# A change to a kernel

A Trainium2 kernel in Tile. Each change is traced through the code before it is run; then its result is given, and at the end why.

## The inputs

From the reference program:

~~~python
D_MODEL = 1024
BATCH = 1
SEQ = 512
DEPTH = 2
HEAD_DIM = 64
N_HEADS_A = D_MODEL // (2 * HEAD_DIM)
N_HEADS_B = D_MODEL // (2 * HEAD_DIM)
N_KV_B = N_HEADS_B // 4
N_HEADS_C = D_MODEL // HEAD_DIM
WINDOW_B = 128
DILATION_PAIRS = ((128, 1), (512, 4), (2048, 16))
BLOCK = 128
D_FF = 4 * D_MODEL
EPS = 1e-6
EVEN_IN_WIDTH = 3 * N_HEADS_A * HEAD_DIM + N_HEADS_B * HEAD_DIM + 2 * N_KV_B * HEAD_DIM
EVEN_MIX_WIDTH = (N_HEADS_A + N_HEADS_B) * HEAD_DIM
ODD_IN_WIDTH = 3 * N_HEADS_C * HEAD_DIM + N_HEADS_C
ODD_MIX_WIDTH = N_HEADS_C * HEAD_DIM
kernel_name = "hybrid_dilated_swa_sink_fox_sqrelu"
_drawn_inputs = setup_inputs
def setup_inputs(seed: int = 0) -> dict:
    key = jax.random.key(seed)
    ks = jax.random.split(key, 18)
    n_even = (DEPTH + 1) // 2
    n_odd = DEPTH // 2
    d = D_MODEL
    def nrm(k, shape, fan_in):
        return jax.random.normal(k, shape, jnp.float32) * fan_in ** -0.5
    def gain(k, shape):
        return 1.0 + 0.02 * jax.random.normal(k, shape, jnp.float32)
    return {
        "x": jax.random.normal(ks[0], (BATCH, SEQ, d), jnp.float32),
        "g_mix": gain(ks[1], (DEPTH, d)),
        "g_mlp": gain(ks[2], (DEPTH, d)),
        "w_in_even": nrm(ks[3], (n_even, d, EVEN_IN_WIDTH), d),
        "a_q_gain": gain(ks[4], (n_even, HEAD_DIM)),
        "a_k_gain": gain(ks[5], (n_even, HEAD_DIM)),
        "b_q_gain": gain(ks[6], (n_even, HEAD_DIM)),
        "b_k_gain": gain(ks[7], (n_even, HEAD_DIM)),
        "b_sinks": 0.5 * jax.random.normal(ks[8], (n_even, N_HEADS_B), jnp.float32),
        "w_out_even": nrm(ks[9], (n_even, EVEN_MIX_WIDTH, d), EVEN_MIX_WIDTH),
        "w_in_odd": nrm(ks[10], (n_odd, d, ODD_IN_WIDTH), d),
        "b_forget": jax.random.uniform(ks[11], (n_odd, N_HEADS_C), jnp.float32, 2.0, 6.0),
        "c_q_gain": gain(ks[12], (n_odd, HEAD_DIM)),
        "c_k_gain": gain(ks[13], (n_odd, HEAD_DIM)),
        "w_out_odd": nrm(ks[14], (n_odd, ODD_MIX_WIDTH, d), ODD_MIX_WIDTH),
        "w_up": nrm(ks[15], (DEPTH, d, D_FF), d),
        "w_down": nrm(ks[16], (DEPTH, D_FF, d), D_FF),
    }
def setup_inputs(seed=0):
    import zlib
    import numpy as np
    out = dict(_drawn_inputs(seed))
    spreads = {}
    factors = {'g_mix': 4.632,
     'a_q_gain': 8.0,
     'a_k_gain': 8.0,
     'b_q_gain': 8.0,
     'b_k_gain': 8.0,
     'c_q_gain': 8.0,
     'c_k_gain': 8.0,
     'b_sinks': 64.0}
    for name, (base, spread) in spreads.items():
        noise = np.random.default_rng([zlib.crc32(name.encode()), seed]).standard_normal(out[name].shape)
        drawn = base * np.exp(spread * noise) if base else spread * noise
        out[name] = __import__('jax').numpy.asarray(drawn.astype(out[name].dtype))
    for name, factor in factors.items():
        out[name] = (out[name] * factor).astype(out[name].dtype)
    return out
~~~

## The kernel

This version passes the check below. Parts that the changes do not touch are left out, as marked.

~~~python
from contextlib import ExitStack
import numpy as np
import concourse.bass as bass
import concourse.tile as tile
from concourse import mybir
from concourse.masks import make_identity
F32 = mybir.dt.float32
F32R = mybir.dt.float32r
BF16 = mybir.dt.bfloat16
I32 = mybir.dt.int32
AF = mybir.ActivationFunctionType
OP = mybir.AluOpType
AX = mybir.AxisListType
PSUM = bass.MemoryType.PSUM
P = 128
S = 512
D = 1024
DC = D // P
NT = S // P
FF = 4096
HD = 64
EPS = 1e-6
BIG = 1e30
HA = 8
HC = 16
RAW = 4
NHI = 7
NLO = 7
PAT_OP = (('pool', 'pool'), ('pool', 'dve'), ('pool', 'dve'), ('act', 'pool'))
SQ = (4, 4, 5, 5, 6, 6, 7, 7, 10)
R = 6
PAT_START = (('act', 'dve'), ('act', 'dve'))
WARM = 24
PSC = 'ggga'
GRAIN = 4
PRE = 0
STARTPIN = 4
JPIN = 1
PEPIN = True
XL = ((0, 0, 256), (0, 256, 512), (1, 0, 512), (1, 0, 0))
SQP = 5
SENG_W = 'vvvv'
FIN15 = (0, 0, 1, 3, 5)
REST = 11
UNP = True
LD1 = 6
PRE0 = 3
LS = 2
FIN = (0, 0, 1, 1, 2)
FIND = (0, 3, 7, 12, 17)
SCALE = (12, 14, 16, 18)
FIN12 = (0, 5)
RPL = 22
SC3 = (1, 3, 5, 7)
STATS = 3
PINS = 'pgva'
TENG = 'vvvv'
BANKS = {'pA': 4, 'pB': 4}
SKEW = 200
LAGS = (1, 1, 1)
PAT_MLP = (("act", "dve"),)
PAT_ATT = (('pool', 'dve'), ('pool', 'pool'))
YLO = 'dve'
SSQ = "vector"
def trunk(ctx, tc, x, g_mix, g_mlp, w_in_even, a_q_gain, a_k_gain, b_q_gain, b_k_gain, b_sinks,
# ... lines 66 to 68 left out
    consts = ctx.enter_context(tc.tile_pool(name="consts", bufs=1))
    small = ctx.enter_context(tc.tile_pool(name="small", bufs=2))
    act = ctx.enter_context(tc.tile_pool(name="act", bufs=14))
    wp = ctx.enter_context(tc.tile_pool(name="wp", bufs=3))
    ps = ctx.enter_context(tc.tile_pool(name="ps", bufs=1, space=PSUM))
    dram = ctx.enter_context(tc.tile_pool(name="dram", bufs=1, space=bass.MemoryType.DRAM))
    def bank(tag, name):
        return ps.tile([P, 512], F32, tag=tag, bufs=BANKS[tag], name=name)
    def slot(name):
        return act.tile([P, 2, 512], F32R, tag="act", name=name)
    def acc_slot(name):
        return act.tile([P, 2, 512], F32, tag="acc", bufs=4, name=name)
    ident = consts.tile([P, P], F32, name="ident")
    make_identity(nc, ident)
    identb = consts.tile([P, P], BF16, name="identb")
    nc.vector.tensor_copy(identb, ident)
    ones = consts.tile([P, P], F32, name="ones")
    nc.vector.memset(ones, 1.0)
    warm = consts.tile([P, 1], F32, name="warm")
    nc.scalar.activation(warm, ones[:, :1], AF.Exp)
    gcol = consts.tile([P, 40], F32, name="gcol")
    gg = consts.tile([P, 3], F32, name="gg")
    nsink = consts.tile([P, HA], F32, name="nsink")
    bfor = consts.tile([P, HC], F32, name="bfor")
    maskb = consts.tile([P, P], BF16, name="maskb")
# ... lines 94 to 96 left out
    xsp = dram.tile([DC // 2, P, 2, 512], F32, name="xsp")
    csp = dram.tile([HC, S], F32, name="csp")
    rcol = consts.tile([P, NT], F32, name="rcol")
    ecol = consts.tile([P, NT], F32, name="ecol")
    cnt = {"hi": 0, "start": STARTPIN}
    def rsqrt_small(dst, v):
        n = v.shape[2]
        y, t1 = (small.tile([P, NT * 8], F32, tag=f"rsq{i}", name="rsq")[:, :NT * n]
                 .rearrange("p (t h) -> p t h", h=n) for i in range(2))
        b = small.tile([P, NT * 8], I32, tag="rsqb", name="rsqb")[:, :NT * n].rearrange("p (t h) -> p t h", h=n)
        nc.vector.tensor_scalar(b, v.bitcast(I32), 1, None, op0=OP.logical_shift_right)
        nc.vector.tensor_scalar(y.bitcast(I32), b, -1.0, float(0x5f3759df), op0=OP.mult, op1=OP.add)
        for k in range(3):
            nc.vector.scalar_tensor_tensor(t1, v, -0.5, y, op0=OP.mult, op1=OP.mult)
            nc.vector.tensor_mul(t1, t1, y)
            nc.vector.scalar_tensor_tensor(dst if k == 2 else y, t1, 1.5, y, op0=OP.add, op1=OP.mult)
    def col_stats(ms):
        v = small.tile([P, NT], F32, tag="msv", name="msv")
        nc.vector.tensor_scalar(v, ms, 1.0 / D, EPS, op0=OP.mult, op1=OP.add)
        nc.vector.tensor_scalar_mul(ecol, v, EPS)
        rsqrt_small(rcol.unsqueeze(2), v.unsqueeze(2))
    def in_order(m):
        if cnt["start"]:
            tc.keep_in_program_order(m)
    def split(dst_h, dst_l, src, eng, lo="dve"):
        if eng == "act":
            in_order(nc.scalar.copy(dst_h, src))
        elif eng == "pool":
            nc.gpsimd.tensor_scalar(dst_h, src, 1.0, 1.0, op0=OP.mult, op1=OP.mult)
        else:
            nc.vector.tensor_copy(dst_h, src)
        in_order((nc.gpsimd if lo == "pool" else nc.vector).tensor_sub(dst_l, src, dst_h.bitcast(F32)))
    def scale_split(dst_h, dst_l, src, g):
        in_order(nc.scalar.activation(dst_h, src, AF.Copy, scale=g))
        in_order(nc.vector.scalar_tensor_tensor(dst_l, src, g, dst_h.bitcast(F32), op0=OP.mult, op1=OP.subtract))
    def mm3(o, wh, wl, xh, xl, start, stop, pin=False, more=False):
        m = nc.tensor.matmul(o, wh, xh, start=start, stop=False, skip_group_check=more)
        if pin:
            tc.keep_in_program_order(m)
        nc.tensor.matmul(o, wl, xh, start=False, stop=False, skip_group_check=more)
        nc.tensor.matmul(o, wh, xl, start=False, stop=stop, skip_group_check=more)
    def parts(src, eng):
        shape = list(src.shape)
        hi = wp.tile(shape, F32R, tag="whi", bufs=NHI, name="whi")
        lo = wp.tile(shape, F32R, tag="wlo", bufs=NLO, name="wlo")
        split(hi, lo, src, *eng)
        return hi, lo
    def load_w(srcs, w, kw, pat):
        raw = wp.tile([P, kw, w], F32, tag="wraw", bufs=RAW, name="wraw")
        for k, c, src in srcs:
            n, m = src.shape
            nc.sync.dma_start(raw[:, k:k + n // P, c:c + m], src.rearrange("(k p) c -> p k c", p=P))
        m = max(512 // w, 1)
        res = []
        for k in range(0, kw, m):
            cnt["hi"] += 1
            hi, lo = parts(raw[:, k:min(k + m, kw)], pat[cnt["hi"] % len(pat)])
            res += [(hi[:, j], lo[:, j]) for j in range(min(m, kw - k))]
        return res
    def layer_attention(li, hT, w_in, w_out, stats=None):
        with ExitStack() as c2:
            ap = c2.enter_context(tc.tile_pool(name=f"att{li}", bufs=1, reuse_waits="tile"))
            if li == 0:
                dist = ap.tile([P, 512], mybir.dt.float16, tag="dist", name="dist")
                lt = ap.tile([P, 512], F32, tag="lt", name="lt")
                lb = ap.tile([P, 256], BF16, tag="lb", name="lb")
            vset = [ap.tile([P, NT, 4, P], F32R, tag=f"v{i}", name=f"v{i}") for i in range(2)]
            p3 = ap.tile([P, 2, 512], F32R, tag="PT3", name="PT3")
            nc.gpsimd.memset(p3[:, :, 256:384].bitcast(F32), 0.0)
            def project(cols, use, pat=PAT_ATT, ahead=False):
                n = sum(b - a for a, b in cols)
                outs = [bank("pA", f"pj{t}") for t in range(NT)]
                pairs = 0
                kw = 4 if n == 256 else 2
                w = 1024 // kw if n <= 512 and n in (256, 512) else n
                for k0 in range(0, DC, kw):
                    srcs, o = [], 0
                    for a, b in cols:
                        srcs.append((0, o, w_in[k0 * P:(k0 + kw) * P, a:b]))
                        o += b - a
                    ws = load_w(srcs, w, kw, pat)
                    if ahead:
                        yield 0
                    last = k0 + kw == DC
                    for m in range(NT if last else kw):
                        for k, t in ([(k0 + kk, m) for kk in range(kw)] if last else [(k0 + m, t) for t in range(NT)]):
                            kk = k - k0
                            o = outs[t][:, :n]
                            ts = slice(t * P, (t + 1) * P)
                            xh, xl = hT[k][:, 0, ts], hT[k][:, 1, ts]
                            hi, lo = ws[kk]
                            nc.tensor.matmul(o, xh, hi[:, :n], start=k == 0, stop=False)
                            nc.tensor.matmul(o, xh, lo[:, :n], start=False, stop=False)
                            nc.tensor.matmul(o, xl, hi[:, :n], start=False, stop=k == DC - 1)
                            pairs += 1
                            if pairs % GRAIN == 0:
                                yield GRAIN / 32 * n
                use(outs)
                yield 0
            def norm_heads(outs, nh, sq_tag="sq", sq_bufs=1 + li):
                w = nh * HD
                qk = [ap.tile([P, 2, 512], F32, tag="qk", bufs=4, name="qk") for _ in range(2)]
                ss = small.tile([P, NT, 8], F32, tag="ss", name="ss")
                for t in range(NT):
                    q = qk[t // 2][:, t % 2, :w]
                    nc.scalar.copy(q, outs[t][:, :w])
                    sq = ap.tile([P, 512], F32, tag=sq_tag, bufs=sq_bufs, name="sq")
                    nc.scalar.activation(sq[:, :w], outs[t][:, :w], AF.Square)
                    nc.vector.reduce_sum(ss[:, t, :nh], sq[:, :w].rearrange("p (h d) -> p h d", d=HD), axis=AX.X)
                v = small.tile([P, NT, 8], F32, tag="ssv", name="ssv")
                nc.vector.scalar_tensor_tensor(v[:, :, :nh], ss[:, :, :nh], 1.0 / HD,
                                               ecol.unsqueeze(2).to_broadcast([P, NT, nh]), op0=OP.mult, op1=OP.add)
                rs = small.tile([P, NT, 8], F32, tag="rs", name="rs")
                rsqrt_small(rs[:, :, :nh], v[:, :, :nh])
                for t in range(NT):
                    q = qk[t // 2][:, t % 2, :w].rearrange("p (h d) -> p h d", d=HD)
                    nc.vector.tensor_mul(q, q, rs[:, t, :nh].unsqueeze(2).to_broadcast([P, nh, HD]))
                return qk
            def head_T(qk, off):
                pt = bank("pB", "qkT")
                for t in range(NT):
                    nc.tensor.transpose(pt[:, t * P:(t + 1) * P], qk[t // 2][:, t % 2, off:off + P], ident)
                return pt
            def prep_q(qk, off):
                pt = head_T(qk, off)
                both = act.tile([P, 2, 512], F32R, tag="acc", bufs=4, name="qs")
                nc.scalar.copy(both[:, 0], pt)
                nc.vector.tensor_sub(both[:, 1], pt, both[:, 0].bitcast(F32))
                q = ap.tile([P, 2, 512], F32R, tag="Q", bufs=2, name="Q")
                for h in range(2):
                    r = slice(h * HD, (h + 1) * HD)
                    r2 = slice((1 - h) * HD, (2 - h) * HD)
                    nc.sync.dma_start(q[r, h].bitcast(F32), both[r, 0].bitcast(F32))
                    nc.sync.dma_start(q[r2, h].bitcast(F32), both[r, 1].bitcast(F32))
                return q
            def prep_k(qk, off, g):
                pt = head_T(qk, off)
                both = act.tile([P, 2, 512], F32R, tag="acc", bufs=4, name="ks")
                scale_split(both[:, 0], both[:, 1], pt, g)
                ks = []
                for h in range(2):
                    k = ap.tile([P, 2, 512], F32R, tag="K", bufs=3, name="K")
                    r = slice(h * HD, (h + 1) * HD)
                    for r2 in (r, slice((1 - h) * HD, (2 - h) * HD)):
                        nc.sync.dma_start(k[r2].bitcast(F32), both[r].bitcast(F32))
                    ks.append(k)
                return ks
            def prep_v(outs, off, nh, i):
                V = vset[i % 2]
                for t in range(NT):
                    src = outs[t][:, off:off + nh * HD].rearrange("p (h d) -> p h d", d=HD)
                    scale_split(V[:, t, :nh, :HD], V[:, t, :nh, HD:], src, rcol[:, t:t + 1])
                return V
            def scores(q, k, j, kind, h, pr):
                bias = ap.tile([P, 512], F32, tag="bias", bufs=2, name="bias")
                if kind == "a":
                    nc.vector.scalar_tensor_tensor(bias, dist, -8.0 * float(slopes[HA + h]), lt, op0=OP.mult, op1=OP.add)
                elif kind == "b":
                    nc.vector.scalar_tensor_tensor(bias[:, :256], dist[:, 256:], -8.0 * float(slopes[h]), lb,
                                                   op0=OP.mult, op1=OP.add)
                else:
                    nc.sync.dma_start(bias, csp[h:h + 1, :].to_broadcast([P, S]))
                negm = small.tile([P, NT], F32, tag="negm", name="negm")
                den = small.tile([P, NT], F32, tag="den", name="den")
                rden = small.tile([P, NT], F32, tag="rden", name="rden")
                ps_ = []
                for i in range(NT):
                    qs = q[:, j, i * P:(i + 1) * P]
                    s = bank("pB", "S")
                    if kind == "b":
                        k0 = max(i - 1, 0) * P
                        n, nv = 256, (P if i == 0 else 256)
                    else:
                        k0 = 0
                        nv = (i + 1) * P
                        n = max(nv, 256)
                    nc.tensor.matmul(s[:, :n], qs, k[:, 0, k0:k0 + n], start=True, stop=False)
                    nc.tensor.matmul(s[:, :n], qs, k[:, 1, k0:k0 + n], start=False, stop=kind != "c")
                    if kind == "c":
                        nc.tensor.matmul(s[:, i * P:(i + 1) * P], identb, maskb, start=False, stop=True)
                        b = bias[:, :nv]
                    elif kind == "a":
                        b = bias[:, 384 - i * P:512]
                    else:
                        b = bias[:, 256 - nv:256]
                    p = ap.tile([P, (i + 1) * P + (4 if i < 2 else 0)], F32, tag=f"P{i}", bufs=2, name="P")
                    ne = nv
                    if kind == "b":
                        nc.gpsimd.tensor_copy(p[:, nv:nv + 1], nsink[:, h:h + 1])
                        ne = nv + 1
                    nc.vector.tensor_tensor_reduce(
                        out=p[:, :nv], in0=s[:, :nv], in1=b, op0=OP.add, op1=OP.min, scale=-0.125,
                        scalar=nsink[:, h:h + 1] if kind == "b" else 3e38, accum_out=negm[:, i:i + 1])
                    nc.scalar.activation(p[:, :ne], p[:, :ne], AF.Exp, scale=-1.0, bias=negm[:, i:i + 1],
                                         accum_out=den[:, i:i + 1])
                    pr.append(p)
                    ps_.append(p[:, :nv])
                    if i >= 2:
                        i0 = 0 if i == 2 else 3
                        nc.vector.reciprocal(rden[:, i0:i + 1], den[:, i0:i + 1])
                        for n in range(i0, i + 1):
                            if PSC[n] == "a":
                                nc.scalar.activation(ps_[n], ps_[n], AF.Copy, scale=rden[:, n:n + 1])
                            else:
                                nc.gpsimd.tensor_scalar(ps_[n], ps_[n], rden[:, n:n + 1], 1.0, op0=OP.mult, op1=OP.mult)
                    yield
            def values(pr, kind, V, vs, yf, j):
                pts = []
                for c in range(NT):
# ... lines 306 to 312 left out
                    if c < 2:
                        d = ap.tile([P, 2, 512 - c * P], F32R, tag=f"PT{c}", bufs=1, name="PT")
# ... lines 315 to 327 left out
                for n_, c in enumerate((0, 2, 1, 3) if kind == "b" else (0, 1, 2, 3)):
                    rhs, cols = pts[c]
                    for part in range(2):
                        nc.tensor.matmul(po[:, cols], V[:, c, vs], rhs[:, part], start=n_ == 0 and part == 0,
                                         stop=n_ == 3 and part == 1, skip_group_check=True)
                r = slice(j * HD, (j + 1) * HD)
                nc.scalar.copy(yf[r], po[HD:])
                nc.vector.tensor_add(yf[r], po[:HD], yf[r])
                yield
            ys = [None] * 8
            def head_values(prev):
                if prev is None:
                    return
                pr, kind, V, vs, yf, j, n = prev
                yield from values(pr, kind, V, vs, yf, j)
                if j:
                    y = slot(f"y{li}_{n}")
                    ys[n] = y
                    split(y[:, 0], y[:, 1], yf, "act", YLO)
            last_head = [None]
            pair = []
            def attend(get, koff, V, vslot, kind, h0, np_, y0, then=None):
                for p_ in range(np_):
                    q, kk = pair.pop(0) if pair else get(p_)
                    yf = ap.tile([P, 512], F32, tag="yf", bufs=1, name="yf")
                    yield
                    for j in range(2):
                        h = h0 + 2 * p_ + j
                        pr = []
                        old = head_values(last_head[0])
                        for i, _ in enumerate(scores(q, kk[j], j, kind, h, pr)):
                            yield
                            if j and i == PRE and p_ + 1 < np_:
                                pair.append(get(p_ + 1))
                            elif j and i == PRE and then is not None and then[0] in st:
                                pair.append(then[1](0))
                            if i >= LAGS["abc".index(kind)] and next(old, 0) is None:
                                yield
                        for _ in old:
                            yield
                        last_head[0] = (pr, kind, V(), vslot(2 * p_ + j), yf, j, y0 + p_)
            def last_values():
                for _ in head_values(last_head[0]):
                    yield
                last_head[0] = None
            def chain(*gens):
                for g in gens:
                    yield from g
            def run(att, dense, points):
                a = d = 0
                while att is not None:
                    (a0, d0), (a1, d1) = next((p, q) for p, q in zip(points, points[1:]) if a < q[0] or q is points[-1])
                    if dense is not None and d < d0 + (d1 - d0) * (a - a0) / (a1 - a0):
                        c = next(dense, None)
                        if c is None:
                            dense = None
                        else:
                            d += c
                    elif next(att, "end") == "end":
                        att = None
                    else:
                        a += 1
                if dense is not None:
                    for _ in dense:
                        pass
            accs = []
            def out_weights(pairs, c0):
                np_ = len(pairs)
                w = 1024 // np_
                runs, k = [], 0
                while k < np_:
                    m = k
                    while m + 1 < np_ and pairs[m + 1] == pairs[m] + 1:
                        m += 1
                    runs.append((k, 0, w_out[pairs[k] * P:(pairs[m] + 1) * P, c0 * P:c0 * P + w]))
                    k = m + 1
                return load_w(runs, w, np_, PAT_OP)
            def out_part(pairs, first, finish=None, tiles=None):
                np_ = len(pairs)
                w = 1024 // np_
                tiles = tiles or {}
                for c in range(DC):
                    c0, e = c // (w // P) * (w // P), c % (w // P)
                    if c0 not in tiles:
                        tiles[c0] = out_weights(pairs, c0)
                    ws = tiles[c0]
                    cw = slice(e * P, (e + 1) * P)
                    if first and c % 2 == 0:
                        xl = wp.tile([P, 2, 512], F32, tag="wraw", bufs=RAW, name="xl")
                        nc.sync.dma_start(xl, xsp[c // 2])
                        accs.append(acc_slot(f"acc{li}_{c // 2}"))
                    o = bank("pA", "op")
                    for kk, n in enumerate(pairs):
                        mm3(o, ws[kk][0][:, cw], ws[kk][1][:, cw], ys[n][:, 0], ys[n][:, 1], kk == 0, kk == np_ - 1)
                    a = accs[c // 2][:, c % 2]
                    nc.vector.tensor_add(a, o, xl[:, c % 2] if first else a)
                    if finish is not None:
                        finish(c, a)
                    yield 32 * np_
            tiles = {}
            st = {}
            def v_use(g, i):
                def use(outs):
                    st["v", g] = prep_v(outs, 0, 4, i)
                return use
            def qk_use(key, nh, *sq):
                def use(outs):
                    st["qk", key] = norm_heads(outs, nh, *sq)
                return use
            def all_of(gen):
                for _ in gen:
                    pass
            if li == 0:
                def qk_a(g):
                    return project([(g * 256, g * 256 + 256), (512 + g * 256, 512 + g * 256 + 256)], qk_use(g, 8),
                                   *((PAT_START, True) if g == 0 else ()))
                def v_a(g):
                    return project([(1024 + g * 256, 1024 + g * 256 + 256)], v_use(g, 0), PAT_START if g == 0 else PAT_ATT)
                def get_a(g, p_):
                    qk = st["qk", g]
                    return prep_q(qk, p_ * P), prep_k(qk, 256 + p_ * P, gg[:, 0:1])
                def att_a(g, then=None):
                    return attend(lambda p_: get_a(g, p_), 256, lambda: st["v", g], lambda j: j, "a", 4 * g, 2, 2 * g, then)
                def kv_b():
                    def use(outs):
                        st["v", 3] = prep_v(outs, P, 2, 1)
                        st["k", "b"] = norm_heads(outs, 2)
                    return project([(2048, 2304)], use, PAT_START)
                def get_b(p_):
                    if p_ == 0:
                        st["kb"] = prep_k(st["k", "b"], 0, gg[:, 1:2])
                    k = st["kb"][p_ // 2]
                    return prep_q(st["qk", "b"], p_ * P), [k, k]
                def att_b(then):
                    return attend(get_b, 0, lambda: st["v", 3], lambda j: j // 4, "b", 0, 4, 4, then)
                tables, first, qk0 = make_tables(ap, dist, lt, lb), start(ap, hT), qk_a(0)
                next(tables)
                for i, n in enumerate((1, 1 + 8 // GRAIN, 1 + 8 // GRAIN, 1 + 8 // GRAIN)):
                    cnt["start"] = i < STARTPIN
                    next(first)
                    for _ in range(n):
                        next(qk0)
                    if i == 0:
                        next(tables)
                cnt["start"] = False
                for _ in range(8 // GRAIN):
                    next(qk0)
                next(first)
                all_of(qk0)
                all_of(v_a(0))
                run(chain(att_a(0, (("qk", "b"), get_b)), att_b((("qk", 1), lambda p_: get_a(1, p_))), att_a(1), last_values()),
                    chain(kv_b(), project([(1536, 2048)], qk_use("b", 8)), qk_a(1), v_a(1),
                          out_part([0, 1, 4, 5], True), out_part([6, 7], False)),
                    [(0, SKEW / 2), (33, 768 + SKEW), (109, 1536 + SKEW), (152, 2930)])
                last = [2, 3]
            else:
                def qk_c(g):
                    return project([(g * 256, g * 256 + 256), (1024 + g * 256, 1024 + g * 256 + 256)], qk_use(g, 8))
                def v_c(g):
                    return project([(2048 + g * 256, 2048 + g * 256 + 256)], v_use(g, g))
                def vf_c():
                    def use(outs):
                        forget(ap, outs)
                        v_use(0, 0)(outs)
                    return project([(2048, 2304), (3072, 3088)], use, PAT_START)
                def get_c(g, p_):
                    qk = st["qk", g]
                    return prep_q(qk, p_ * P), prep_k(qk, 256 + p_ * P, gg[:, 2:3])
                def att_c(g):
                    return attend(lambda p_: get_c(g, p_), 256, lambda: st["v", g], lambda j: j, "c", 4 * g, 2, 2 * g,
                                  (("qk", g + 1), lambda p_: get_c(g + 1, p_)) if g < 3 else None)
                g = vf_c()
                for _ in range(STATS):
                    next(g)
                stats()
                all_of(g)
                all_of(qk_c(0))
                run(chain(*[att_c(g) for g in range(4)], last_values()),
                    chain(*[f(g) for g in range(1, 4) for f in (qk_c, v_c)],
                          out_part([0, 1, 2, 3], True), out_part([4, 5], False)),
                    [(0, SKEW / 2), (33, 768 + SKEW), (71, 1536 + SKEW), (109, 2304 + SKEW), (152, 3700)])
                last = [6, 7]
            def finish(f):
                all_of(out_part(last, False, f, tiles))
            return accs, finish
    def squares(c, a, ssum, pool, on_pool=0):
        if c == 0:
            nc.scalar.activation(ssum, a, AF.Square)
        else:
            sq = pool.tile([P, 512], F32, tag="b", bufs=2, name="sqx")
            nc.scalar.activation(sq, a, AF.Square)
            (nc.gpsimd if c < on_pool else nc.vector).tensor_add(ssum, ssum, sq)
    def token_sums(ssum, pin=False):
        pc = bank("pB", "pc")
        for t in range(NT):
            m = nc.tensor.matmul(pc[:, t:t + 1], ssum[:, t * P:(t + 1) * P], ones[:, :1], start=True, stop=True)
            if pin:
                tc.keep_in_program_order(m)
        return pc[:, :NT]
    def start(ap, hT):
        xt = [acc_slot(f"x{i}") for i in range(4)]
        def load_x(half, a, b):
            for i in range(2):
                nc.sync.dma_start(xt[2 * half + i][:, :, a:b],
                                  x[0, i * 256:(i + 1) * 256, half * 512 + a:half * 512 + b]
                                  .rearrange("(t p) d -> p t d", p=P))
        def gains(rows, n, o):
            pg = bank("pA", "pg")
            nc.tensor.transpose(pg[:, :n], rows[:n, :], ident[:n, :n])
            in_order(nc.vector.tensor_copy(gcol[:, o:o + n], pg[:, :n]))
        def chunk(c):
# ... lines 539 to 547 left out
            def spill():
                if c % 2 == 0:
                    xs.append(ap.tile([P, 2, 512], F32, tag="qk", bufs=4, name="xs"))
                nc.scalar.copy(xs[-1][:, c % 2], pt)
                if c % 2:
                    nc.gpsimd.dma_start(xsp[c // 2], xs[-1])
            return spill
        w = bank("pA", "warm")
        for _ in range(WARM):
            nc.tensor.matmul(w[:, :P], identb, identb, start=True, stop=True)
        xs, todo = [], []
        ms = small.tile([P, 2, NT], F32, tag="ms0", name="ms0")
        rows = ap.tile([P, P], F32, tag="P0", bufs=2, name="rows")
        nc.sync.dma_start(rows[:16], g_mix.rearrange("l (c p) -> (l c) p", p=P))
        for pair, (half, a, b) in enumerate(XL):
# ... lines 563 to 572 left out
            if pair % 2:
                half = pair // 2
                for t in range(NT):
                    junk = ap.tile([P, 512], F32, tag="sq", bufs=1, name="junk")
# ... lines 577 to 580 left out
        rows = ap.tile([P, P], F32, tag="P0", bufs=2, name="rows")
# ... lines 582 to 585 left out
        sink = small.tile([P, HA], F32, tag="sink", name="sink")
# ... lines 587 to 594 left out
    def make_tables(ap, dist, lt, lb):
        def scratch(dt, tag, name):
            return ap.tile([P, 512], dt, tag=tag, bufs=2, name=name)
# ... lines 598 to 620 left out
    def forget(ap, outs):
        z = ap.tile([P, NT, HC], F32, tag="fz", name="fz")
# ... lines 623 to 628 left out
        e = ap.tile([HC, S], F32, tag="bias", bufs=2, name="fe")
# ... lines 630 to 632 left out
        lf = ap.tile([HC, S], F32, tag="bias", bufs=2, name="lf")
        nc.vector.scalar_tensor_tensor(lf, pz[:HC], 0.0, e, op0=OP.min, op1=OP.subtract)
        nc.vector.tensor_scalar_mul(lf, lf, -8.0)
        one = ap.tile([HC, S], F32, tag="sq", bufs=2, name="one")
        nc.vector.memset(one, 1.0)
        cc = ap.tile([HC, S], F32, tag="yf", bufs=1, name="cc")
        nc.vector.tensor_tensor_scan(cc, one, lf, 0.0, op0=OP.mult, op1=OP.add)
        nc.scalar.dma_start(csp, cc)
    def mlp(li, accs, attention_end, last):
        with ExitStack() as c2:
            mp = c2.enter_context(tc.tile_pool(name=f"mlp{li}", bufs=1, reuse_waits="tile"))
            ssum = consts.tile([P, 512], F32, tag="ssum", name="ssum")
            xin = mp.tile([P, 2, DC, 512], F32R, tag="xin", name="xin")
            pinned = [False]
            def pin(flag, m):
                if flag in PINS and (pinned[0] or not UNP):
                    tc.keep_in_program_order(m)
            def vec(m):
                pin("v", m)
            def sca(m):
                pin("a", m)
            def pool(m):
                pin("g", m)
            late = []
            def halves(dst_h, dst_l, src):
                sca(nc.scalar.copy(dst_h, src))
                late.append(lambda: vec(nc.vector.tensor_sub(dst_l, src, dst_h.bitcast(F32))))
            def catch_up():
                fs = list(late)
                late.clear()
                for f in fs:
                    f()
            def finish(c, a):
                scale_split(xin[:, 0, c], xin[:, 1, c], a, gcol[:, 16 + 8 * li + c:17 + 8 * li + c])
                if c == LD1:
                    load(1)
                catch_up()
            def t_sums(b, t):
                b11, b12, b21, b22 = (b[:, i // 2, i % 2 * 256:i % 2 * 256 + 256] for i in range(4))
                t1, t3, t2, t4 = (t[:, i // 2, i % 2 * 256:i % 2 * 256 + 256] for i in range(4))
                for e, (o, x, y) in zip(TENG, ((t1, b12, b11), (t3, b22, b12), (t2, b22, t1), (t4, b21, t2))):
                    if e == "v":
                        vec(nc.vector.tensor_sub(o, x, y))
                    else:
                        pool(nc.gpsimd.tensor_sub(o, x, y))
            def mean_squares():
                if last:
                    vec(nc.vector.tensor_scalar(r2col, token_sums(ssum, True), 1.0 / D, EPS, op0=OP.mult, op1=OP.add))
                    vec(nc.vector.reciprocal(r2col, r2col))
                    return
                pr = bank("pB", "r2")
                tc.keep_in_program_order(nc.tensor.matmul(pr, ones, ssum, start=True, stop=True))
                vec(nc.vector.tensor_scalar(ssum, pr, 1.0 / D, EPS, op0=OP.mult, op1=OP.add))
            def scale(a, eng="g"):
                if eng == "v":
                    vec(nc.vector.tensor_mul(a, a, ssum))
                else:
                    pool(nc.gpsimd.tensor_mul(a, a, ssum))
            def scale_residual(dp, eng="gg"):
                for e in range(2):
                    scale(accs[dp][:, e], eng[e])
            r2col = small.tile([P, NT], F32, tag="r2col", name="r2col")
# ... lines 695 to 708 left out
            NP = len(pos)
            raws, sums, ready, res, store = {}, {}, {}, {}, {}
            wd = w_down[li].rearrange("(u e p) c -> e p u c", e=2, p=P)
            def load(j):
                if j in raws or j >= len(items) or items[j][0] == "T":
                    return
                it = items[j]
                raws[j] = [wp.tile([P, 4, 256], F32, tag="wraw", bufs=RAW, name="wraw") for _ in range(2)]
                for h in range(2):
                    if it[0] != "U":
                        src = wd[h, :, 4 * it[1]:4 * it[1] + 4, it[2] * 256:it[2] * 256 + 256]
                    else:
                        src = w_up[li, h * 512:(h + 1) * 512, it[1] * 256:it[1] * 256 + 256].rearrange(
                            "(k p) c -> p k c", p=P)
                    nc.sync.dma_start(raws[j][h], src)
            LOADS = {-2: 11, -1: 21, 0: 22, 6: 12, 16: 220}
            def load_t(n):
                for j, it in enumerate(items):
# ... lines 727 to 730 left out
                    for kp in range(2):
                        if q in (11, 12, 220):
                            r = wp.tile([P, 2, 512], F32, tag="wraw", bufs=RAW, name="wraw")
                        else:
                            r = mp.tile([P, 2, 512], F32, tag="mraw", bufs=4, name="mraw")
# ... lines 736 to 753 left out
            def quarter(j, q):
                return raws[j][q % 10 - 1][:, :, (q // 10 - 1) * P:(q // 10) * P]
            def ws(j, i):
# ... lines 757 to 760 left out
                s = sums[j, i] = mp.tile([P, 4, P], F32, tag=f"s{i}", bufs=1, name="s")
# ... lines 762 to 769 left out
            ORDER = ((11, "b11", "X"), (1, "t1", "Z"), (2, "t2", "Y"), (4, "b22", "Z"), (3, "t3", "Y"), (12, "b21", "X"),
                     (22, "t4", "Y"))
            def early(n):
                if n < NP:
                    j, p = pos[n]
                    load(j)
                    load_t(n)
                    if items[j][0] == "D" and ORDER[p][0] < 10:
                        ws(j, ORDER[p][0])
            def prep(n):
# ... lines 780 to 782 left out
                if items[j][0] == "T":
                    i = {1: 22, 2: 22, 3: 21, 4: 22, 22: 220}.get(ORDER[p // 4][0], ORDER[p // 4][0])
                    hi = wp.tile([P, 512], F32R, tag="whi", bufs=NHI, name="whi")
                    lo = wp.tile([P, 512], F32R, tag="wlo", bufs=NLO, name="wlo")
# ... lines 787 to 794 left out
                hi = wp.tile([P, 4, P], F32R, tag="whi", bufs=NHI, name="whi")
                lo = wp.tile([P, 4, P], F32R, tag="wlo", bufs=NLO, name="wlo")
                halves(hi, lo, src)
                ready[n] = hi, lo
            def up(j, p, hi, lo):
                if p % 2 == 0:
                    res[j, p] = bank(("pA", "pB")[items[j][1] % 2 if last else j % 2], "up")
                o = res[j, p - p % 2]
                for k in range(4):
                    x = xin[:, :, 4 * (p % 2) + k]
                    mm3(o, hi[:, k], lo[:, k], x[:, 0], x[:, 1], p % 2 == 0 and k == 0, bool(p % 2 and k == 3),
                        "p" in PINS and k == 0 and pinned[0])
            def up_end(j, p):
                if p == 0:
                    res[j] = mp.tile([P, 2, 512], F32, tag="u", bufs=2, name="u")
                if p % 2:
                    sca(nc.scalar.activation(res[j][:, p // 2], res[j, p - 1], AF.Relu))
            def direct(j, p, hi, lo):
                if p % 2 == 0:
                    res[j, p] = bank(("pA", "pB")[j % 2], "dn")
                o = res[j, p - p % 2]
                for k in range(4):
                    v = store[12 + k, p % 2]
                    mm3(o, hi[:, k], lo[:, k], v[:, 0], v[:, 1], p % 2 == 0 and k == 0, bool(p % 2 and k == 3), k == 0)
            def direct_end(j, p):
# ... lines 820 to 824 left out
                if c == 0:
                    res["ssum2"] = consts.tile([P, 512], F32, tag="ssum", name="ssum2")
# ... lines 827 to 863 left out
                def block(b, k, hi, lo):
                    s = store[4 * items[j][1] + k][name]
                    o = res[j, bk][b]
                    sh, sl = (s(part)[:, b * P:(b + 1) * P] for part in range(2))
                    m = nc.tensor.matmul(o, sh, hi, start=new and k == 0, stop=False, skip_group_check=not new)
                    pin("p", m)
                    nc.tensor.matmul(o, sh, lo, start=False, stop=False, skip_group_check=not new)
                    nc.tensor.matmul(o, sl, hi, start=False, stop=k == 3, skip_group_check=not new)
# ... lines 872 to 896 left out
            def rest_T(n):
                e, t, b = n // 4, n // 2 % 2, n % 2
                if b == 0:
                    pool_, tag, bufs = {(0, 0): (act, "act", 14), (0, 1): (mp, "rest", 1)}.get((e, t), (act, "acc", 4))
                    rest[e, t] = pool_.tile([P, 2, 512], F32, tag=tag, bufs=bufs, name="rest")
                m = 2 * t + b
                pt = bank("pB", "rT")
                for c in range(4):
                    pin("p", nc.tensor.transpose(pt[:, c * P:(c + 1) * P],
                                                 accs[2 * e + c // 2][:, c % 2, m * P:(m + 1) * P], ident))
                sca(nc.scalar.copy(rest[e, t][:, b], pt))
            def mm_half(o, wh, wl, b, start, stop, pin_, more):
                m = nc.tensor.matmul(o, wh, b(0), start=start, stop=False, skip_group_check=more)
                if pin_:
                    pin("p", m)
                nc.tensor.matmul(o, wl, b(0), start=False, stop=False, skip_group_check=more)
                nc.tensor.matmul(o, wh, b(1), start=False, stop=stop, skip_group_check=more)
            def combine(j, p):
                i, _, bk = ORDER[p]
                o = res[j, bk]
                a = accs[items[j][2]]
                if i == 11:
                    sca(nc.scalar.copy(res[j, "Y"], o))
                else:
                    e, t = {2: (0, 1), 1: (1, 1), 3: (1, 1), 12: (0, 0), 22: (1, 0), 4: (0, 1)}[i]
                    x = a[:, e, t * 256:t * 256 + 256]
                    vec(nc.vector.tensor_add(x, o, x))
            def unit_end(j):
                u = items[j][1]
                v = res[j]
                def square():
                    for e in range(2):
                        sca(nc.scalar.activation(v[:, e], v[:, e], AF.Square))
                def whole(e):
                    s = slot("s") if u < 15 else mp.tile([P, 2, 512], F32R, tag="t24", bufs=2, name="s")
                    halves(s[:, 0], s[:, 1], v[:, e])
                    store[u, e] = s
                def part(e):
                    sca(nc.scalar.activation(v[:, e], v[:, e], AF.Square))
                    scale(v[:, e], "v")
                    whole(e)
                    if u == 15:
                        catch_up()
                if not last and u >= 12:
                    return [lambda: part(0), lambda: part(1)]
                def tsum():
                    t = res[j, "t"] = mp.tile([P, 2, 512], F32, tag="t", bufs=1, name="t")
                    t_sums(v, t)
                def b_part():
                    s = mp.tile([P, 2, 256], F32R, tag="b11", bufs=5, name="b11")
                    halves(s[:, 0], s[:, 1], v[:, 0, :256])
                    s2 = slot("b2")
                    halves(s2[:, 0], s2[:, 1], v[:, 1])
                    store[u] = {"b11": lambda part: s[:, part], "b21": lambda part: s2[:, part, :256],
                                "b22": lambda part: s2[:, part, 256:]}
                def t_part(i):
                    if i and u % 4 == 0 and u:
                        s = mp.tile([P, 2, 512], F32R, tag="t24", bufs=2, name="t24")
                    else:
                        s = slot("t13" if i == 0 else "t24")
                    halves(s[:, 0], s[:, 1], res[j, "t"][:, i])
                    for n, o in ((("t1", 0), ("t3", 256)), (("t2", 0), ("t4", 256)))[i]:
                        store[u][n] = lambda part, o=o: s[:, part, o:o + 256]
# ... lines 960 to 963 left out
            def at(n, f):
                todo.setdefault(n, []).append(f)
            def plan(j):
                if items[j][0] != "U":
                    return
                u = items[j][1]
                n0 = first[j + 1]
                if not last and u >= 12:
                    offs = FIN12 if u == 12 else (0, 1)
                else:
                    offs = FIN15 if u == 15 else FIND if u % 4 == 0 and u else FIN
                for i, f in enumerate(unit_end(j)):
                    at(n0 + offs[i], f)
            class sq_pool:
                @staticmethod
                def tile(shape, dt, tag=None, bufs=None, name=None):
                    return mp.tile([P, 512], F32, tag="sq", bufs=2, name=name)
# ... lines 981 to 986 left out
            else:
# ... lines 988 to 990 left out
                at(RPL, lambda: vec(nc.vector.reciprocal(ssum, ssum)))
            def end(n):
                if n < 0:
                    return
                j, p = pos[n]
                {"U": up_end, "D": combine, "E": direct_end, "T": combine_t}[items[j][0]](j, p)
                if not last and items[j] == ("U", 15):
                    if p % 2:
                        unit_end(j)[p // 2]()
                elif n + 1 == NP or pos[n + 1][0] != j:
                    plan(j)
# ... lines 1002 to 1034 left out
    accs, end = layer_attention(0, [], w_in_even[0], w_out_even[0])
    hT, stats = mlp(0, accs, end, False)
    accs, end = layer_attention(1, hT, w_in_odd[0], w_out_odd[0], stats)
    mlp(1, accs, end, True)
_INS = ["x", "g_mix", "g_mlp", "w_in_even", "a_q_gain", "a_k_gain", "b_q_gain", "b_k_gain", "b_sinks",
        "w_out_even", "w_in_odd", "b_forget", "c_q_gain", "c_k_gain", "w_out_odd", "w_up", "w_down"]
def kernel(**inputs):
# ... lines 1042 to 1045 left out
    for name in _INS:
        a = np.ascontiguousarray(inputs[name])
        arrays[f"in_{name}"] = a
        args.append(nc.dram_tensor(f"in_{name}", a.shape, mybir.dt.from_np(a.dtype), kind="ExternalInput").ap())
    o = nc.dram_tensor("out_0", (1, S, D), F32, kind="ExternalOutput").ap()
# ... lines 1051 to 1056 left out
~~~

## The check

Each version is built for the chip and then run in the instruction-level simulator with its race detector on. The run must end, and the outputs must be finite and agree with the reference within bounds. A version can fail by a data race, a semaphore race, a deadlock, NaN or inf, wrong values, a read of memory that it has not written, or a refusal by the build. The simulator fills memory that was never written with NaN and refuses most reads of bytes that still belong to an earlier tile. Tile gives a tile its slot at its first write; tiles of one tag take their slots in the order in which the code first writes them, while other ready work may be reordered; a deadlock over slots is found when the kernel is built.

## Change 1, to the kernel above

~~~diff
--- before.py
+++ after.py
@@ -1,4 +1,4 @@
-from contextlib import ExitStack
+from contextlib import ExitStack, contextmanager
 import numpy as np
 import concourse.bass as bass
 import concourse.tile as tile
@@ -34,6 +34,8 @@
 PSC = 'ggga'
 GRAIN = 4
 PRE = 0
+LATER = 0
+LATER_PAIR = 0
 STARTPIN = 4
 JPIN = 1
 PEPIN = True
@@ -98,6 +100,11 @@
     csp = dram.tile([HC, S], F32, name="csp")
     rcol = consts.tile([P, NT], F32, name="rcol")
     ecol = consts.tile([P, NT], F32, name="ecol")
+    @contextmanager
+    def later(n):
+        tc.cur_priority += n
+        yield
+        tc.cur_priority -= n
     cnt = {"hi": 0, "start": STARTPIN}
     def rsqrt_small(dst, v):
         n = v.shape[2]
@@ -193,24 +200,30 @@
                                 yield GRAIN / 32 * n
                 use(outs)
                 yield 0
-            def norm_heads(outs, nh, sq_tag="sq", sq_bufs=1 + li):
+            def norm_heads(outs, nh):
                 w = nh * HD
-                qk = [ap.tile([P, 2, 512], F32, tag="qk", bufs=4, name="qk") for _ in range(2)]
+                if nh > 2:
+                    qk = [ap.tile([P, 2, 512], F32, tag="qk", bufs=4, name="qk") for _ in range(2)]
+                else:
+                    qk = act.tile([P, 2, 512], F32, tag="acc", bufs=4, name="kb")
+                    qk = [qk[:, i].rearrange("p (t c) -> p t c", t=2) for i in range(2)]
                 ss = small.tile([P, NT, 8], F32, tag="ss", name="ss")
                 for t in range(NT):
-                    q = qk[t // 2][:, t % 2, :w]
-                    nc.scalar.copy(q, outs[t][:, :w])
-                    sq = ap.tile([P, 512], F32, tag=sq_tag, bufs=sq_bufs, name="sq")
-                    nc.scalar.activation(sq[:, :w], outs[t][:, :w], AF.Square)
-                    nc.vector.reduce_sum(ss[:, t, :nh], sq[:, :w].rearrange("p (h d) -> p h d", d=HD), axis=AX.X)
-                v = small.tile([P, NT, 8], F32, tag="ssv", name="ssv")
-                nc.vector.scalar_tensor_tensor(v[:, :, :nh], ss[:, :, :nh], 1.0 / HD,
-                                               ecol.unsqueeze(2).to_broadcast([P, NT, nh]), op0=OP.mult, op1=OP.add)
-                rs = small.tile([P, NT, 8], F32, tag="rs", name="rs")
-                rsqrt_small(rs[:, :, :nh], v[:, :, :nh])
-                for t in range(NT):
-                    q = qk[t // 2][:, t % 2, :w].rearrange("p (h d) -> p h d", d=HD)
-                    nc.vector.tensor_mul(q, q, rs[:, t, :nh].unsqueeze(2).to_broadcast([P, nh, HD]))
+                    nc.scalar.copy(qk[t // 2][:, t % 2, :w], outs[t][:, :w])
+                with later(LATER):
+                    for t in range(NT):
+                        q = qk[t // 2][:, t % 2, :w]
+                        sq = ap.tile([P, 512], F32, tag="sq", bufs=1 + li, name="sq")
+                        nc.scalar.activation(sq[:, :w], q, AF.Square)
+                        nc.vector.reduce_sum(ss[:, t, :nh], sq[:, :w].rearrange("p (h d) -> p h d", d=HD), axis=AX.X)
+                    v = small.tile([P, NT, 8], F32, tag="ssv", name="ssv")
+                    nc.vector.scalar_tensor_tensor(v[:, :, :nh], ss[:, :, :nh], 1.0 / HD,
+                                                   ecol.unsqueeze(2).to_broadcast([P, NT, nh]), op0=OP.mult, op1=OP.add)
+                    rs = small.tile([P, NT, 8], F32, tag="rs", name="rs")
+                    rsqrt_small(rs[:, :, :nh], v[:, :, :nh])
+                    for t in range(NT):
+                        q = qk[t // 2][:, t % 2, :w].rearrange("p (h d) -> p h d", d=HD)
+                        nc.vector.tensor_mul(q, q, rs[:, t, :nh].unsqueeze(2).to_broadcast([P, nh, HD]))
                 return qk
             def head_T(qk, off):
                 pt = bank("pB", "qkT")
@@ -358,9 +371,11 @@
                         for i, _ in enumerate(scores(q, kk[j], j, kind, h, pr)):
                             yield
                             if j and i == PRE and p_ + 1 < np_:
-                                pair.append(get(p_ + 1))
+                                with later(LATER_PAIR):
+                                    pair.append(get(p_ + 1))
                             elif j and i == PRE and then is not None and then[0] in st:
-                                pair.append(then[1](0))
+                                with later(LATER_PAIR):
+                                    pair.append(then[1](0))
                             if i >= LAGS["abc".index(kind)] and next(old, 0) is None:
                                 yield
                         for _ in old:
@@ -378,12 +393,13 @@
                 while att is not None:
                     (a0, d0), (a1, d1) = next((p, q) for p, q in zip(points, points[1:]) if a < q[0] or q is points[-1])
                     if dense is not None and d < d0 + (d1 - d0) * (a - a0) / (a1 - a0):
-                        c = next(dense, None)
-                        if c is None:
+                        c = next(dense, "end")
+                        if c == "end":
                             dense = None
-                        else:
+                        elif c is not None:
                             d += c
-                    elif next(att, "end") == "end":
+                            continue
+                    if next(att, "end") == "end":
                         att = None
                     else:
                         a += 1
@@ -406,6 +422,8 @@
                 np_ = len(pairs)
                 w = 1024 // np_
                 tiles = tiles or {}
+                while any(ys[n] is None for n in pairs):
+                    yield None
                 for c in range(DC):
                     c0, e = c // (w // P) * (w // P), c % (w // P)
                     if c0 not in tiles:
@@ -423,7 +441,7 @@
                     nc.vector.tensor_add(a, o, xl[:, c % 2] if first else a)
                     if finish is not None:
                         finish(c, a)
-                    yield 32 * np_
+                    yield 16 * np_
             tiles = {}
             st = {}
             def v_use(g, i):
@@ -478,7 +496,7 @@
                 run(chain(att_a(0, (("qk", "b"), get_b)), att_b((("qk", 1), lambda p_: get_a(1, p_))), att_a(1), last_values()),
                     chain(kv_b(), project([(1536, 2048)], qk_use("b", 8)), qk_a(1), v_a(1),
                           out_part([0, 1, 4, 5], True), out_part([6, 7], False)),
-                    [(0, SKEW / 2), (33, 768 + SKEW), (109, 1536 + SKEW), (152, 2930)])
+                    [(0, SKEW), (33, 768 + SKEW), (109, 1536 + SKEW), (152, 2304)])
                 last = [2, 3]
             else:
                 def qk_c(g):
@@ -505,7 +523,7 @@
                 run(chain(*[att_c(g) for g in range(4)], last_values()),
                     chain(*[f(g) for g in range(1, 4) for f in (qk_c, v_c)],
                           out_part([0, 1, 2, 3], True), out_part([4, 5], False)),
-                    [(0, SKEW / 2), (33, 768 + SKEW), (71, 1536 + SKEW), (109, 2304 + SKEW), (152, 3700)])
+                    [(0, SKEW), (33, 768 + SKEW), (71, 1536 + SKEW), (109, 2304 + SKEW), (152, 3072)])
                 last = [6, 7]
             def finish(f):
                 all_of(out_part(last, False, f, tiles))
~~~

### Trace

1. The diff, hunk by hunk.
- Import of `contextmanager`; constants `LATER = 0` and `LATER_PAIR = 0`.
- `later(n)`: adds and subtracts `n` on `tc.cur_priority`; touches no memory.
- `norm_heads`: loses its sq arguments; for `nh` = 2 the copy goes to one [P,2,512] tile of tag "acc" (bufs 4) instead of two of tag "qk"; Square reads the SBUF copy instead of the PSUM bank.
- `attend`: the two prefetches sit in `later`.
- `run`: handles a yielded `None`; when dense waits or ends, attention steps in the same turn.
- `out_part`: yields `None` until every `ys` it needs exists; each `c` now costs 16·np_ instead of 32·np_.
- The points of both `run` calls: first value 200 instead of 100, last 2304 and 3072.

2. Does the 2-head view address the right bytes? `qk[:, i].rearrange("p (t c) -> p t c", t=2)` makes [P,2,256] of 512 columns. Here w = 2·64 = 128, so `qk[t // 2][:, t % 2, :w]` writes columns 0..127 or 256..383 of half t // 2. The only reader outside `norm_heads` is `prep_k(st["k", "b"], 0, ...)`, whose `head_T` reads `off:off + P` = 0..127 at the same indices. Every byte read was written by `nc.scalar.copy(qk[t // 2][:, t % 2, :w], outs[t][:, :w])`. The comprehension reads the tile before the name `qk` is rebound. The columns never written are never read.

3. Are the statistics unchanged? The copy runs for all four t, then Square reads q, then `reduce_sum` fills `ss[:, t, :nh]`, and only the last loop multiplies q in place. The square sees unscaled fp32 values, the same as PSUM held. The 1-buffer "sq" tile is rotated by a reader that comes earlier in code than the next write. The operands are SBUF on ScalarE and VectorE, both legal. `qk_use(key, nh, *sq)` passes no extra argument at any printed call, so the shorter signature fits.

4. How many attention steps are there? A pair yields once, then each head yields 4 times from `scores` and, by the count implied by the points, 5 times from the previous head's values. That is 19 per pair, minus 5 for the first head: 2 pairs give 33, att_b adds 76 = 109, att_a(1) adds 38 = 147, and `last_values` adds 5 = 152. The constants 33, 109, 152 agree, as do 33, 71, 109, 152 in layer 1.

5. When does kb hold its "acc" slot? In layer 0, kv_b costs 8·32 = 256, so its `use` runs once the target 200 + 23.27·a exceeds 256, at a = 3. The holders just before it are qs and ks of `get_a(0, 0)`. Next come qs and ks of `get_a(0, 1)`, after a = 6. kb is last read at the head of `get_b(0)`: `st["kb"] = prep_k(...)` transposes it before asking for another "acc" tile. With kb holding one slot, three remain for qs and ks, whose readers are DMAs right behind. Even under strict rotation, the fourth tile after kb is the qs of `get_b(0)`, behind kb's reader. No cycle.

6. Does the new pace alter where `get_b(0)` is called? The check runs after step 25 (14 for pair 0, then 1 + 9 + 1). There the target is 200 + 581.8 = 781.8, above 256 + 512 = 768, so ("qk","b") is in `st` and the prefetch fires. Formerly 100 + 657.6 = 757.6 did not reach it. This prefetch is new, so its slots matter. "K" has 3: pair 1 holds two, the first new tile takes the third, and the second waits for pair 1's j = 0 tile, whose matmuls are earlier in code. "Q" has 2, and the older q belongs to a finished pair. V for kind b was set at a = 3. Closed by program order.

7. The accumulators are the dangerous holders: `accs.append(acc_slot(...))` takes all 4 "acc" slots until after the attention. Could a later qs or ks find none? Dense before `out_part` costs 256 + 512 + 512 + 256 = 1536. Between a = 33 and 109 the target is 968 + 10.1·(a − 33), passing 1536 at a = 90. With np_ = 4 a `c` costs 64: c = 2 needs target above 1664, at a = 102; c = 4 above 1792, at a = 114 (slope now 568/43 = 13.2); c = 6 above 1920, at a = 123. The last attention requests are qs and ks of `get_a(1, 1)`, after step 109 + 1 + 9 + 1 = 120. Three accumulators are held then and one slot is free.

8. Is one slot enough? qs takes it; its readers are a copy, a subtract and four DMAs into Q, whose other holder is the current pair. ks then takes it, read by DMAs into K, whose second tile waits for the j = 0 tile of the current pair, already scored in code. The fourth accumulator at a = 123 follows ks. Every wait points to earlier code. The margin is three attention steps, but the schedule is fixed at trace time.

9. Layer 1: dense before `out_part` is 3·768 = 2304. Slope 20.2 from (71, 1736) passes 2304 at a = 100; c = 2 lands at 106, c = 4 at 114, c = 6 at 123. `get_c(3, 1)` again falls after 120: three held, one free. The same close holds.

10. Does the earlier pace overwrite V or qk in code before a read? Layer 0: `v_a(1)` rewrites vset[0] at a = 90; att_a(0)'s last values end near 43. Layer 1: v_c(2) at a = 62 against 43, and v_c(3) at a = 100 against 81. Tag "qk": a(1) at a = 64 takes tiles of a(0), last read after a = 6; qk_c(2) at 49 and qk_c(3) at 88 take tiles read after 6 and 44. All are written after their readers.

11. Can the `None` wait spin for ever? In `run`, `None` falls through to `next(att, "end")`, so attention advances. ys[5] is set near a = 81 and layer 1's ys[3] near 81, before `out_part` starts. The trailing `for _ in dense` runs after `last_values`, when all ys exist. `out_part([6, 7])` starts at d = 2048, a = 133, after ys[7] near 119.

12. `later` adds 0 and no yield sits inside its `with`. Whether `tc.cur_priority` is assignable is not shown. Part of `values` is left out, and its five yields rest on the agreement in step 4. PSUM tags are unchanged: `project` frees its four pA banks at `use`, earlier than before.

13. Weighing: no fault was found. The riskiest access is the qs/ks pair after step 120 with three accumulators resident, closed by c = 6 coming only at a = 123; next is kb in "acc", closed by `prep_k` reading it before its own tile. The forecast is that the check passes.

Verdict before the run: it passes the check (chance of passing: 88 in 100).

### Result

The version passed the check.

## Why change 1 passed

A near version deadlocked:

~~~text
DeadlockException: Deadlock detected!
Tile qs_2496 (needed by I-2497, InstTensorCopy from kernel.py::236) is waiting for a slot of tag 'acc' of pool 'act' (bufs=4); all of that tag's slots are held by acc0_0_2023, acc0_1_2150, acc0_2_2323, acc0_3_2447.
Tile wraw_2997 (needed by I-2999, InstDMACopy from kernel.py::741) is waiting for a slot of tag 'wraw' (without tag= or offset=, a tile's tag is its name) of pool 'wp' (bufs=4); all of that tag's slots are held by wraw_2865, wraw_2970, wraw_2971, wraw_2996.
If the tiles on a line above must be live at the same time, raise bufs= for their tag or give some of them another tag.
  line 1069, in kernel: with tile.TileContext(nc) as tc:
~~~

From that version to this one:

~~~diff
--- before.py
+++ after.py
@@ -59,5 +59,5 @@
 TENG = 'vvvv'
 BANKS = {'pA': 4, 'pB': 4}
-SKEW = 300
+SKEW = 200
 LAGS = (1, 1, 1)
 PAT_MLP = (("act", "dve"),)
~~~

The tightest place is tag "acc", which has 4 slots. `accs.append(acc_slot(...))` keeps one for every second `c` of the first `out_part` and holds all four until after the attention. Yet `prep_q` and `prep_k` still need one for the last pair's qs and ks.

In layer 0 that request comes at attention step 109 + 11 = 120. The fourth accumulator is written when `out_part` reaches c = 6, at a dense cost of 1536 + 6·64 = 1920.

With `SKEW = 200`, the points line gives 1736 at step 109 and a slope of 568/43 = 13.2. The target passes 1920 at step 123, so qs and ks find the fourth slot free.

With `SKEW = 300` the target is 1836 at 109 and the slope 468/43 = 10.9, so c = 6 falls at step 117, before the request. The near version's message shows exactly this: qs_2496 waits while acc0_0 to acc0_3 hold every slot. Those accumulators cannot finish, since the remaining `last = [2, 3]` part needs the y of the waiting pair. The wraw line is likely a consequence.

The rule, four slots and a holder that outlives the requester, comes from the code and the message.

On a chip. No chip run of this version is shown, and a pass in the simulator leaves that open.

The trace in hindsight. The forecast was right. Steps 7 and 8 decided it: three accumulators at step 120, the fourth at 123, a margin of three steps; the near version's run confirms that ordering as the limit. Step 10 is false in one number: "qk_c(3) at 88". Its `use` runs once the target exceeds 2048; from (71, 1736) at 20.2 a step that is a = 87. The close stands, because those tiles were last read after 44. Step 8 wrongly lists a copy among the readers of qs: `nc.scalar.copy(both[:, 0], pt)` writes it, and its readers are the subtract and the four DMAs; the close there is not affected. The other schedule numbers recount correctly. The step counts from step 4 on rest on the partly left-out `values` and were inferred from the points; step 12 names this. The pass settles that `tc.cur_priority` can be assigned.

To carry over. When a change repaces interleaved generators that share one tag, compute at which step each long-lived tile is first written and at which step the last short-lived request comes. Check that a slot is still free at that request.
